# A change to a kernel

A Trainium2 kernel in Tile for eight cores. Each change is traced through the code before it is run; then its result is given, and at the end why.

## The inputs

From the reference program:

~~~python
D_MODEL = 1024
BATCH = 1
SEQ = 2048
DEPTH = 1
CHUNK = 64
GMLP_BLOCK = 128
SB_QBLOCK = 128
MIX_WIDTH = D_MODEL
WIDTH_A = MIX_WIDTH // 2
WIDTH_B = MIX_WIDTH - WIDTH_A
HEAD_DIM = 64
HEADS_A = WIDTH_A // HEAD_DIM
HEADS_B = WIDTH_B // HEAD_DIM
IN_WIDTH = 3 * WIDTH_A + 4 * WIDTH_B
DEEPNORM_ALPHA = (2 * DEPTH) ** 0.25
DEEPNORM_BETA = (8 * DEPTH) ** -0.25
LN_EPS = 1e-5
kernel_name = "hybrid_gmlp_stickbreaking_deepnorm_adaln"
_first_inputs = setup_float32
_narrow_inputs = setup_float32
_drawn_inputs = setup_float32
def setup_float32(seed: int = 0) -> dict:
    key = jax.random.key(0)
    ks = jax.random.split(key, 12)
    f32 = jnp.float32
    x = jax.random.normal(ks[0], (BATCH, SEQ, D_MODEL), f32)
    c = jax.random.normal(ks[1], (BATCH, D_MODEL), f32)
    w_ada = jax.random.normal(ks[2], (DEPTH, D_MODEL, 3 * D_MODEL), f32) * (0.1 * D_MODEL ** -0.5)
    b_ada = jax.random.normal(ks[3], (DEPTH, 3 * D_MODEL), f32) * 0.02
    w_in = jax.random.normal(ks[4], (DEPTH, D_MODEL, IN_WIDTH), f32) * D_MODEL ** -0.5
    ln_v_g = 1.0 + 0.02 * jax.random.normal(ks[5], (DEPTH, WIDTH_A), f32)
    ln_v_b = 0.02 * jax.random.normal(ks[6], (DEPTH, WIDTH_A), f32)
    w_spatial = jax.random.normal(ks[7], (DEPTH, HEADS_A, GMLP_BLOCK, GMLP_BLOCK), f32) * GMLP_BLOCK ** -0.5
    b_spatial = 1.0 + 0.02 * jax.random.normal(ks[8], (DEPTH, HEADS_A, GMLP_BLOCK), f32)
    w_out = jax.random.normal(ks[9], (DEPTH, MIX_WIDTH, D_MODEL), f32) * (MIX_WIDTH ** -0.5 * DEEPNORM_BETA)
    ln_g = 1.0 + 0.02 * jax.random.normal(ks[10], (DEPTH, D_MODEL), f32)
    ln_b = 0.02 * jax.random.normal(ks[11], (DEPTH, D_MODEL), f32)
    return {"x": x, "c": c, "w_ada": w_ada, "b_ada": b_ada, "w_in": w_in,
            "ln_v_g": ln_v_g, "ln_v_b": ln_v_b, "w_spatial": w_spatial, "b_spatial": b_spatial,
            "w_out": w_out, "ln_g": ln_g, "ln_b": ln_b}
def setup_float32(seed=0):
    import zlib
    import numpy as np
    out = dict(_first_inputs(seed))
    spreads = {}
    factors = {'b_ada': 4.771,
     'ln_v_g': 8.0,
     'ln_v_b': 8.0,
     'b_spatial': 8.0,
     'ln_g': 2.923,
     'ln_b': 2.83}
    for name, (base, spread) in spreads.items():
        noise = np.random.default_rng([zlib.crc32(name.encode()), seed]).standard_normal(out[name].shape)
        drawn = base * np.exp(spread * noise) if base else spread * noise
        out[name] = __import__('jax').numpy.asarray(drawn.astype(out[name].dtype))
    for name, factor in factors.items():
        out[name] = (out[name] * factor).astype(out[name].dtype)
    return out
def setup_float32(seed=0):
    out = dict(_narrow_inputs(seed))
    wider = {'ln_v_g': 6.09, 'ln_v_b': 5.61, 'b_spatial': 5.46, 'ln_g': 3.28, 'ln_b': 3.29}
    for name, times in wider.items():
        mean = out[name].mean()
        out[name] = (mean + times * (out[name] - mean)).astype(out[name].dtype)
    return out
def setup_float32(seed=0):
    import zlib
    import numpy as np
    out = dict(_drawn_inputs(seed))
    spreads = {}
    factors = {}
    for name, (base, spread) in spreads.items():
        noise = np.random.default_rng([zlib.crc32(name.encode()), seed]).standard_normal(out[name].shape)
        drawn = base * np.exp(spread * noise) if base else spread * noise
        out[name] = __import__('jax').numpy.asarray(drawn.astype(out[name].dtype))
    for name, factor in factors.items():
        out[name] = (out[name] * factor).astype(out[name].dtype)
    return out
def setup_inputs():
    return {k: jnp.asarray(v).astype(jnp.bfloat16) for k, v in setup_float32(0).items()}
~~~

## The kernel

This version passes the check below.

~~~python
import concourse.bass as bass
import concourse.tile as tile
from concourse import mybir
from concourse.libnrt import PhysicalAddress
from concourse.replica_groups import get_dma_mask_from_physical, logical_to_physical_core_id
BF = mybir.dt.bfloat16
F32 = mybir.dt.float32
I32 = mybir.dt.int32
AF = mybir.ActivationFunctionType
OP = mybir.AluOpType
AX = mybir.AxisListType
ET = mybir.EngineType
CHUNKS = [(0, 512), (512, 512), (1024, 512), (1536, 256), (1792, 256)]
EXCH = [
    (0, 1024, 1, 2, [(0, 0), (0, 64)]),
    (1024, 512, 2, 1, [(1, 0)]),
    (1536, 256, 3, 1, [(1, 64)]),
    (1792, 256, 4, 1, [(1, 96)]),
]
GROUPS = [list(range(8))]
ALPHA = 2.0 ** 0.25
ALPHA_HI = 1.1875
EPS = 1e-5
def input_shard_spec():
    ax = ("core_a", "core_b", "hbm")
    return {
        "w_ada": (None, None, ax),
        "b_ada": (None, ax),
        "ln_v_g": (None, ax),
        "ln_v_b": (None, ax),
        "w_spatial": (None, ax, None, None),
        "b_spatial": (None, ax, None),
    }
def rsqrt(nc, pool, var, n, tag):
    ve = pool.tile([128, n], F32, name=f"ve_{tag}")
    nc.vector.tensor_scalar(ve[:], var, 0.0, EPS, OP.max, OP.add)
    sh = pool.tile([128, n], I32, name=f"sh_{tag}")
    nc.vector.tensor_scalar(sh[:], ve[:].bitcast(I32), 1, None, OP.arith_shift_right)
    y = pool.tile([128, n], F32, name=f"y_{tag}")
    nc.vector.tensor_scalar(y[:].bitcast(I32), sh[:], -1.0, float(0x5F3759DF), OP.mult, OP.add)
    t = pool.tile([128, n], F32, name=f"t_{tag}")
    for _ in range(2):
        nc.vector.tensor_tensor(t[:], y[:], y[:], OP.mult)
        nc.vector.tensor_tensor(t[:], t[:], ve[:], OP.mult)
        nc.vector.tensor_scalar(t[:], t[:], -0.5, 1.5, OP.mult, OP.add)
        nc.vector.tensor_tensor(y[:], y[:], t[:], OP.mult)
    return y
def to_rank0(tc, cc, sem, dst, src):
    for arm in tc.SwitchCoreId([ET.Pool]):
        me = arm.logical % 8
        phys = [logical_to_physical_core_id(arm.logical - me + r, arm.node_id_4) for r in range(8)]
        masks = [get_dma_mask_from_physical(p, phys[0]) for p in phys]
        pa = PhysicalAddress.from_phys(phys[0], node_id=arm.node_id_4)
        cc.remote_dma(dst[:, me, :], src, remote_sem=sem, pid=pa.pnc, routing_id=pa.rid, dma_engine_mask=masks[me])
        if me == 0:
            cc.wait_inc(sem, sum(m.bit_count() for m in masks), acquire=[dst])
def kernel(tc: tile.TileContext, ins: dict, outs: list) -> None:
    nc = tc.nc
    with (
        tc.sbuf_pool(name="const", bufs=1) as cp,
        tc.sbuf_pool(name="work", bufs=3) as wp,
        tc.psum_pool(name="ps", bufs=1) as pp,
        tc.manual_schedule(engines={ET.PE, ET.Activation, ET.DVE, ET.SP}),
    ):
        body(tc, nc, ins, outs, cp, wp, pp)
def body(tc, nc, ins, outs, cp, wp, pp):
    out = outs[0]
    mm = nc.tensor.matmul
    dve = nc.vector
    act = nc.scalar
    x = ins["x"][0]
    w_in = ins["w_in"][0]
    w_out = ins["w_out"][0]
    early = tc.sbuf_pool(name="early", bufs=1)
    ep = early.__enter__()
    crow = cp.tile([8, 128], BF, name="crow")
    bada = cp.tile([3, 128], BF, name="bada")
    wada = ep.tile([128, 8, 384], BF, name="wada")
    nc.sync.dma_start(out=crow[:], in_=ins["c"][0].rearrange("(k p) -> k p", p=128))
    nc.sync.dma_start(out=bada[:], in_=ins["b_ada"][0].rearrange("(j p) -> j p", p=128))
    nc.sync.dma_start(out=wada[:], in_=ins["w_ada"][0].rearrange("(k p) n -> p k n", p=128))
    wt = ep.tile([128, 8, 448], BF, name="wt")
    w_in_v = w_in.rearrange("(k p) n -> p k n", p=128)
    def load_w(i, sec):
        return nc.sync.dma_start(out=wt[:, :, i * 64 : (i + 1) * 64], in_=w_in_v[:, :, bass.ds(pid * 64 + sec * 512, 64)])
    xs = ep.tile([128, 16, 1024], BF, name="xs")
    def load_x(t):
        return nc.sync.dma_start(out=xs[:, t : t + 2, :], in_=x[t * 128 : (t + 2) * 128, :].rearrange("(t p) d -> p t d", p=128))
    load_x(0)
    pid = nc.partition_id()
    load_w(0, 3)
    load_w(1, 4)
    load_x(2)
    ident = cp.tile([128, 128], BF, name="ident")
    nc.gpsimd.memset(ident[:], 0.0)
    nc.gpsimd.affine_select(out=ident[:], in_=ident[:], pattern=[[-1, 128]], compare_op=OP.not_equal,
                            fill=1.0, base=0, channel_multiplier=1)
    ones = cp.tile([128, 128], BF, name="ones")
    dve.memset(ones[:], 1.0)
    kT = cp.tile([128, 2048], BF, name="kT")
    qT = cp.tile([128, 2048], BF, name="qT")
    dve.memset(kT[64:128, :], 0.0)
    dve.memset(qT[64:128, :], 0.0)
    vpad = cp.tile([128, 16, 128], BF, name="vpad")
    dve.memset(vpad[:, :, 0:64], 0.0)
    warm = cp.tile([1, 1], F32, name="warm")
    dve.memset(warm[:], 0.0)
    act.activation(warm[:], warm[:], AF.Softplus)
    ptc = pp.tile([128, 8], BF, name="ptc", tag="misc", bufs=1)
    nc.tensor.transpose(ptc[:], crow[:], ident[:8, :8])
    cT = cp.tile([128, 8], BF, name="cT")
    dve.tensor_copy(cT[:], ptc[:])
    pm = pp.tile([128, 3], F32, name="pm", tag="misc", bufs=1)
    for j in range(3):
        mm(pm[:, j : j + 1], bada[:], ident[:3, j : j + 1], start=True, stop=False)
        for k in range(8):
            mm(pm[:, j : j + 1], wada[:, k, j * 128 : (j + 1) * 128], cT[:, k : k + 1], start=False, stop=(k == 7))
    modr = cp.tile([128, 3], F32, name="modr")
    gate_inst = dve.tensor_copy(modr[:], pm[:])
    modall = cp.tile([128, 8, 3], F32, name="modall")
    with tc.collective(replica_groups=GROUPS, shared_outs=[modall[:]], sems=1) as cc:
        inc = cc.remote_dma_broadcast_einops(modall[:], modr[:], remote_sem=cc.sems[0], repeat="R p f -> S p R f")
        cc.wait_inc(cc.sems[0], inc, acquire=[modall[:]])
    modf = modall[:].rearrange("p r f -> p (r f)")
    late_loads = [load_x(4), load_x(6), load_w(4, 0), load_w(5, 1), load_w(6, 5)]
    late_loads += [load_x(8), load_x(10), load_x(12), load_x(14), load_w(2, 2), load_w(3, 6)]
    for ld in late_loads:
        tc.add_manual_dep(ld.ins, gate_inst.ins.name, mybir.DependencyInfo(mybir.DependencyClass.Sync, mybir.DependencyReason.DATA), reason="queue order")
    lnvg = cp.tile([128, 64], BF, name="lnvg")
    lnvb = cp.tile([128, 64], BF, name="lnvb")
    wsp = cp.tile([128, 128], BF, name="wsp")
    bsp = cp.tile([128, 1], BF, name="bsp")
    nc.sync.dma_start(out=lnvg[:], in_=ins["ln_v_g"][0].partition_broadcast(128))
    nc.sync.dma_start(out=lnvb[:], in_=ins["ln_v_b"][0].partition_broadcast(128))
    nc.sync.dma_start(out=wsp[:], in_=ins["w_spatial"][0, 0])
    nc.sync.dma_start(out=bsp[:], in_=ins["b_spatial"][0, 0].rearrange("(p o) -> p o", o=1))
    wo = cp.tile([128, 8, 1024], BF, name="wo")
    nc.sync.dma_start(out=wo[0:64], in_=w_out[0:512, :].rearrange("(h p) n -> p h n", p=64))
    nc.sync.dma_start(out=wo[64:128], in_=w_out[512:1024, :].rearrange("(h p) n -> p h n", p=64))
    xr = cp.tile([128, 2, 1024], BF, name="xr")
    for q0, n, _, nsub, slots in EXCH:
        j, p0 = slots[0]
        nc.sync.dma_start(out=xr[p0 : p0 + n // 8, j, :], in_=x[bass.ds(pid * (n // 8) + q0, n // 8), :])
    lns = {}
    for G in (2, 4):
        P, NW = 128 // G, 1024 // G
        for nm in ("ln_g", "ln_b"):
            dst = lns[nm, G] = cp.tile([128, NW], BF, name=f"{nm}{G}")
            for g in range(G):
                nc.sync.dma_start(out=dst[g * P : (g + 1) * P, :], in_=ins[nm][0, g * NW : (g + 1) * NW].partition_broadcast(P))
    cs = cp.tile([128, 16, 128], BF, name="cs")
    nc.gpsimd.memset(cs[:, :, 0:64], 0.0)
    nc.gpsimd.memset(cs[:, :, 64:128], 1.0)
    for b in (64, 96):
        v = cs[:, :, b : b + 32]
        nc.gpsimd.affine_select(out=v, in_=v, pattern=[[1, 16], [-1, 32]], compare_op=OP.is_gt, fill=0.0, base=0, channel_multiplier=0)
    for b in (64, 96):
        v = kT[b : b + 16, :].rearrange("p (t f) -> p t f", f=128)
        nc.gpsimd.affine_select(out=v, in_=v, pattern=[[-1, 16], [0, 128]], compare_op=OP.not_equal,
                                fill=-1.0, base=0, channel_multiplier=1)
    tri = cp.tile([128, 128], BF, name="tri")
    nc.gpsimd.memset(tri[:], -1.0)
    nc.gpsimd.affine_select(out=tri[:], in_=tri[:], pattern=[[-1, 128]], compare_op=OP.is_ge,
                            fill=0.0, base=0, channel_multiplier=1)
    neg = cp.tile([128, 128], BF, name="neg")
    nc.gpsimd.memset(neg[:], 0.0)
    nc.gpsimd.affine_select(out=neg[:], in_=neg[:], pattern=[[1, 128]], compare_op=OP.is_gt,
                            fill=-1.0e30, base=0, channel_multiplier=-1)
    onesc = cp.tile([128, 128], BF, name="onesc")
    nc.gpsimd.memset(onesc[:], 1.0 / 128.0)
    ida = []
    for i, val in enumerate((ALPHA_HI, ALPHA - ALPHA_HI)):
        a = cp.tile([128, 128], BF, name=f"ida{i}")
        nc.gpsimd.tensor_scalar(a[:], ident[:], val, None, OP.mult)
        ida.append(a)
    pairs = {}
    for G in (2, 4):
        pr = pairs[G] = cp.tile([128, 128], F32, name=f"pair{G}")
        nc.gpsimd.memset(pr[:], 0.0)
        for g in range(1 - G, G):
            nc.gpsimd.affine_select(out=pr[:], in_=pr[:], pattern=[[-1, 128]], compare_op=OP.not_equal,
                                    fill=1.0 / G, base=g * (128 // G), channel_multiplier=1)
    xT = cp.tile([128, 8, 2048], BF, name="xT")
    def tr(t):
        px = pp.tile([128, 8, 128], BF, name="px", tag="px", bufs=2)
        for k in range(8):
            nc.tensor.transpose(px[:, k, :], xs[:, t, k * 128 : (k + 1) * 128], ident[:])
        dst = xT[:, :, t * 128 : (t + 1) * 128]
        if t == 3:
            dve.tensor_copy(dst[:, 0:5, :], px[:, 0:5, :])
            act.copy(dst[:, 5:8, :], px[:, 5:8, :])
        elif t % 2 == 0 or t >= 4:
            dve.tensor_copy(dst, px[:])
        else:
            act.copy(dst, px[:])
    for t in range(4):
        tr(t)
    shT = cp.tile([128, 8], BF, name="shT")
    sc1 = cp.tile([128, 8], F32, name="sc1")
    dve.tensor_scalar(sc1[:], modf[:, 8:16], 1.0, None, OP.add)
    dve.tensor_copy(shT[:], modf[:, 0:8])
    ws = cp.tile([128, 8, 448], BF, name="ws")
    def scale_w(lo, hi, eng):
        for k in range(8):
            eng.tensor_scalar(ws[:, k, lo:hi], wt[:, k, lo:hi], sc1[:, k : k + 1], None, OP.mult)
    scale_w(0, 128, dve)
    colb = cp.tile([128, 2], F32, name="colb")
    def col_bias(g, f):
        pb = pp.tile([128, 1], F32, name="pb", tag="pp", bufs=2)
        for k in range(8):
            mm(pb[:], wt[:, k, g * 128 : (g + 1) * 128], shT[:, k : k + 1], start=(k == 0), stop=(k == 7))
        dve.tensor_copy(colb[:, g : g + 1], pb[:])
    zs = cp.tile([128, 2048], BF, name="zs")
    ug = cp.tile([128, 16, 128], BF, name="ug")
    fill = []
    L = {}
    def add(cost, f):
        fill.append((cost, f))
    def unit_col(c, g):
        cols = slice(c * 512, (c + 1) * 512)
        p = [None]
        def step(k):
            def f():
                if k == 0:
                    p[0] = pp.tile([128, 512], F32, name="pcol", tag="pp", bufs=2)
                mm(p[0][:], ws[:, k, g * 128 : (g + 1) * 128], xT[:, k, cols], start=(k == 0), stop=(k == 7))
                if k == 7:
                    L["col", g, c] = True
                    if g == 0:
                        dve.tensor_scalar(qT[0:64, cols], p[0][0:64, :], colb[0:64, 0:1], 0.125, OP.add, OP.mult)
                        dve.tensor_scalar(kT[0:64, cols], p[0][64:128, :], colb[64:128, 0:1], None, OP.add)
                    else:
                        dve.tensor_scalar(zs[:, cols], p[0][:], colb[:, 1:2], 0.5, OP.add, OP.mult)
            return f
        for k in range(8):
            add(512, step(k))
    rowb = cp.tile([128, 192], BF, name="rowb")
    def unit_row(t):
        p = [None]
        def step(j, k):
            def f():
                if j == 0 and k == 0:
                    p[0] = pp.tile([128, 2, 192], F32, name="prow", tag="pp", bufs=2)
                mm(p[0][:, j, :], xT[:, k, (t + j) * 128 : (t + j + 1) * 128], ws[:, k, 256:448], start=(k == 0), stop=False)
                if k == 7:
                    mm(p[0][:, j, :], onesc[:], rowb[:], start=False, stop=True)
                    if j == 1:
                        dve.tensor_copy(ug[:, t : t + 2, :], p[0][:, :, 0:128])
                        dve.tensor_copy(vpad[:, t : t + 2, 64:128], p[0][:, :, 128:192])
            return f
        for j in range(2):
            for k in range(8):
                add(192, step(j, k))
    shB = ep.tile([128, 8, 128], BF, name="shB")
    def bias_rows():
        pbr = pp.tile([128, 192], F32, name="pbr", tag="pp", bufs=2)
        for k in range(8):
            mm(pbr[:], shB[:, k, :], wt[:, k, 256:448], start=(k == 0), stop=(k == 7))
        dve.tensor_copy(rowb[:], pbr[:])
    def bias_z():
        col_bias(1, None)
    lp = [None]
    def gate_diag():
        dg = L["dg"] = ep.tile([128, 8, 128], BF, name="dg")
        for j in range(8):
            dve.tensor_scalar(dg[:, j, :], ident[:], modf[:, 16 + j : 17 + j], None, OP.mult)
    gb = L["gb"] = cp.tile([128, 1024], BF, name="gb")
    def gate_rows(n):
        pg = pp.tile([128, 512], F32, name="pg", tag=("misc", "pc")[n], bufs=1)
        mm(pg[:], ones[:], L["dg"][:, n * 4 : n * 4 + 4, :], start=True, stop=True)
        dve.tensor_scalar(gb[:, n * 512 : (n + 1) * 512], pg[:], 1.0, None, OP.add)
    def late_loads2():
        early.__exit__(None, None, None)
        late = tc.sbuf_pool(name="late", bufs=1, reuse_waits="tile")
        lp[0] = late.__enter__()
        L["pool"] = late
        L.update(wog=wo, xr=xr)
    def scale_wo(i):
        h, s = i // 2, slice((i % 2) * 512, (i % 2) * 512 + 512)
        dve.tensor_tensor(wo[:, h, s], wo[:, h, s], L["gb"][:, s], OP.mult)
    mixT = cp.tile([128, 2048], BF, name="mixT")
    def gmlp_a():
        l = lp[0]
        act.activation(ug[:, :, 64:128], ug[:, :, 64:128], AF.Gelu_apprx_tanh)
        act.activation(ug[:, :, 0:64], ug[:, :, 0:64], AF.Gelu_apprx_tanh)
    def gmlp_stats():
        l = lp[0]
        va = ug[:, :, 64:128]
        st = l.tile([128, 2, 16], F32, name="st")
        sqf = l.tile([128, 16, 64], F32, name="sqf")
        dve.tensor_reduce(st[:, 0, :], va, AX.X, OP.add)
        dve.tensor_tensor(sqf[:], va, va, OP.mult)
        dve.tensor_reduce(st[:, 1, :], sqf[:], AX.X, OP.add)
        stall = l.tile([128, 8, 32], F32, name="stall")
        with tc.collective(replica_groups=GROUPS, shared_outs=[stall[:]], sems=1) as cc:
            inc = cc.remote_dma_broadcast_einops(stall[:], st[:].rearrange("p a b -> p (a b)"), remote_sem=cc.sems[0],
                                                 repeat="R p f -> S p R f")
            cc.wait_inc(cc.sems[0], inc, acquire=[stall[:]])
        nc.gpsimd.memset(wsp[0:64, 64:128], 0.0)
        bspf = l.tile([128, 1], F32, name="bspf")
        nc.gpsimd.tensor_copy(bspf[:], bsp[:])
        L["bspf"] = bspf
        L["wspT"] = l.tile([128, 128], BF, name="wspT")
        L["pgate"] = l.tile([128, 16, 64], BF, name="pgate")
        L["stall"] = stall
    def gmlp_b():
        l = lp[0]
        stall = L["stall"]
        va = ug[:, :, 64:128]
        tot = l.tile([128, 32], F32, name="tot")
        dve.tensor_reduce(tot[:], stall[:].rearrange("p r f -> p f r"), AX.X, OP.add)
        dve.tensor_scalar(tot[:], tot[:], 1.0 / 512.0, None, OP.mult)
        mu = tot[:, 0:16]
        var = l.tile([128, 16], F32, name="var")
        dve.tensor_tensor(var[:], mu, mu, OP.mult)
        dve.tensor_tensor(var[:], tot[:, 16:32], var[:], OP.subtract)
        rstd = rsqrt(nc, l, var[:], 16, "v")
        L["vst"] = (mu, rstd)
        L["vh"] = l.tile([128, 16, 64], F32, name="vh")
        L["vhb"] = l.tile([128, 16, 64], BF, name="vhb")
    def gmlp_v(step):
        vh, vhb = L["vh"], L["vhb"]
        mu, rstd = L["vst"]
        B3 = [128, 16, 64]
        if step == 0:
            dve.tensor_tensor(vh[:], ug[:, :, 64:128], mu.unsqueeze(2).to_broadcast(B3), OP.subtract)
        elif step == 1:
            dve.tensor_tensor(vhb[:], vh[:], rstd[:].unsqueeze(2).to_broadcast(B3), OP.mult)
        elif step == 2:
            dve.tensor_tensor(vhb[:], vhb[:], lnvg[:].unsqueeze(1).to_broadcast(B3), OP.mult)
        else:
            dve.tensor_tensor(vhb[:], vhb[:], lnvb[:].unsqueeze(1).to_broadcast(B3), OP.add)
    def gmlp_w():
        pw = pp.tile([128, 128], BF, name="pw", tag="px", bufs=2)
        nc.tensor.transpose(pw[:], wsp[:], ident[:])
        dve.tensor_copy(L["wspT"][:], pw[:])
    def gmlp_mix(h):
        pg_ = L["pgate"]
        pmx = pp.tile([128, 8, 64], F32, name="pmx", tag="px", bufs=2)
        mm(pmx[:], L["wspT"][:], L["vhb"][:, h * 8 : (h + 1) * 8, :], start=True, stop=True)
        dve.scalar_tensor_tensor(pg_[:, h * 8 : (h + 1) * 8, :], pmx[:], L["bspf"][:], ug[:, h * 8 : (h + 1) * 8, 0:64],
                                 OP.add, OP.mult)
    def gmlp_t(h):
        pg_ = L["pgate"]
        pt = pp.tile([64, 8, 128], BF, name="pt", tag="px", bufs=2)
        for j in range(8):
            nc.tensor.transpose(pt[:, j, :], pg_[:, h * 8 + j, :], ident[:])
        cols = slice(h * 1024, (h + 1) * 1024)
        dve.tensor_tensor(mixT[0:64, cols], pt[:].rearrange("p a b -> p (a b)"), zs[0:64, cols], OP.mult)
    def silu(c):
        cols = slice(c * 512, (c + 1) * 512)
        th = wp.tile([128, 512], F32, name="th", bufs=4)
        act.activation(th[:], zs[:, cols], AF.Tanh)
        dve.scalar_tensor_tensor(zs[:, cols], th[:], 1.0, zs[:, cols], OP.add, OP.mult)
    col_bias(0, None)
    unit_col(0, 0)
    for _, f in fill:
        f()
    fill.clear()
    gate_diag()
    for G in (2, 4):
        nc.gpsimd.tensor_scalar(lns["ln_g", G][:], lns["ln_g", G][:], 1.0 / 16.0, None, OP.mult)
    def weave(*units):
        lists = []
        for u in units:
            n = len(fill)
            u()
            lists.append(fill[n:])
            del fill[n:]
        items = [((i + 0.5) / len(l), j, e) for j, l in enumerate(lists) for i, e in enumerate(l)]
        fill.extend(e for *_, e in sorted(items, key=lambda z: z[:2]))
    def unit_tr(lo, hi):
        for t in range(lo, hi):
            add(1024, lambda t=t: tr(t))
    unit_tr(4, 8)
    add(512, lambda: gate_rows(0))
    add(512, lambda: gate_rows(1))
    add(0, lambda: dve.tensor_copy(shB[:], shT[:].unsqueeze(2).to_broadcast([128, 8, 128])))
    unit_col(1, 0)
    add(0, lambda: scale_w(256, 448, dve))
    unit_tr(8, 10)
    add(1536, bias_rows)
    weave(lambda: unit_tr(10, 12), lambda: [unit_row(t) for t in (0, 2)])
    unit_col(2, 0)
    weave(lambda: unit_tr(12, 16), lambda: [unit_row(t) for t in (4, 6)])
    unit_col(3, 0)
    add(0, lambda: scale_w(128, 256, dve))
    for t in range(8, 16, 2):
        unit_row(t)
    add(0, bias_z)
    add(0, late_loads2)
    add(0, gmlp_a)
    unit_col(0, 1)
    add(0, gmlp_stats)
    for c in (1, 2):
        unit_col(c, 1)
    add(0, gmlp_b)
    unit_col(3, 1)
    total = sum(c for c, _ in fill)
    sps = {}
    pcs = {}
    def colsum(c, t, first, last):
        off = max(0, t - 4 * c) * 128
        if first:
            pcs[c] = pp.tile([128, 512], F32, name="pc", tag=("pc", "misc")[c % 2], bufs=1)
        mm(pcs[c][:, off:], cs[:, t, :], sps[c, t][:], start=first, stop=last)
        if last:
            pc = pcs[c]
            cols = slice(c * 512, (c + 1) * 512)
            dve.tensor_copy(qT[64:96, cols], pc[64:96, :])
            hi = wp.tile([128, 512], BF, name="hi", bufs=2)
            dve.tensor_copy(hi[96:128, :], pc[96:128, :])
            dve.tensor_tensor(qT[96:128, cols], pc[96:128, :], hi[96:128, :], OP.subtract)
    def order(c):
        return [*range(4 * c, 4 * c + 4), *range(0, 4 * c)]
    blocks = [(c, t) for c in range(4) for t in order(c)]
    done = 0.0
    pend = []
    nwo = 0
    for i, (c, t) in enumerate(blocks):
        if t == 4 * c:
            slack = 1500
            while ("col", 0, c) not in L or slack > 0:
                slack -= 0 if ("col", 0, c) not in L else fill[0][0]
                cost, f = fill.pop(0)
                f()
                done += cost
        off = max(0, t - 4 * c) * 128
        pz = pp.tile([128, 512], F32, name="pzA", tag="pz", bufs=2)
        diag = t >= 4 * c
        mm(pz[:, off:], kT[:, t * 128 : (t + 1) * 128], qT[:, c * 512 + off : (c + 1) * 512], start=True, stop=not diag)
        if diag:
            mm(pz[:, off : off + 128], ident[:], neg[:], start=False, stop=True)
        sp = cp.tile([128, 512 - off], BF, name=f"sp_{c}_{t}")
        sps[c, t] = sp
        act.activation(sp[:], pz[:, off:], AF.Softplus)
        pend.append((c, t, t == 4 * c, t == order(c)[-1]))
        goal = total * (i + 1) / len(blocks)
        while fill and done < goal:
            cost, f = fill.pop(0)
            f()
            done += cost
        if i >= 20 and nwo < 16:
            scale_wo(nwo)
            nwo += 1
        if len(pend) > 3:
            colsum(*pend.pop(0))
    for _, f in fill:
        f()
    for p in pend:
        colsum(*p)
    while nwo < 16:
        scale_wo(nwo)
        nwo += 1
    gmlp_w()
    recvs, ys, ydst = [], [], []
    base = 0
    xTf = xT[:].rearrange("p a b -> p (a b)")
    for e, (q0, n, _, nsub, _) in enumerate(EXCH):
        NW = n // 8 * 1024 // 128
        recvs.append(lp[0].tile([128, 8, n // 8], BF, name=f"recv{e}"))
        ys.append(lp[0].tile([128, NW], BF, name=f"y{e}"))
        ydst.append(xTf[:, base : base + 8 * NW].rearrange("p (r n) -> p r n", r=8))
        base += 8 * NW
    cc_ = tc.collective(replica_groups=GROUPS, shared_outs=[*(r[:] for r in recvs), *ydst], sems=2 * len(EXCH))
    cc = cc_.__enter__()
    def a2a(e):
        q0, n = EXCH[e][:2]
        src = mixT[:, q0 : q0 + n].rearrange("p (s f) -> p s f", s=8)
        inc = cc.remote_dma_broadcast_einops(recvs[e][:], src, remote_sem=cc.sems[e], rearrange="R p S f -> S p R f")
        cc.wait_inc(cc.sems[e], inc, acquire=[recvs[e][:]])
    def av(k, t, w, off, first, last):
        q0, n = CHUNKS[k]
        if first:
            L["po", k] = pp.tile([128, 512], F32, name="po", tag=("pc", "misc")[k % 2], bufs=1)
        po = L["po", k]
        mm(po[:, off:n], vpad[:, t, :], w[:, off:n], start=first, stop=last)
        if last:
            cols = slice(q0, q0 + n)
            dve.tensor_tensor(mixT[64:128, cols], po[64:128, 0:n], zs[64:128, cols], OP.mult)
            for e, ex in enumerate(EXCH):
                if ex[2] == k and e > 0:
                    a2a(e)
    pys = {}
    def dims(e):
        sb = EXCH[e][1] // 8 // EXCH[e][3]
        G = 128 // sb
        return sb, G, 1024 // G
    def residual(e, u=0):
        sb, G, NW = dims(e)
        j, p0 = EXCH[e][4][u]
        py = pys[e, u] = pp.tile([128, 512], F32, name="py", tag="px", bufs=2)
        for i in range(2):
            for g in range(G):
                mm(py[g * sb : (g + 1) * sb, 0:NW], ida[i][:, p0 : p0 + sb], xr[:, j, g * NW : (g + 1) * NW], start=(i == 0), stop=False)
    def outproj(e, u=0):
        sb, G, NW = dims(e)
        py = pys[e, u]
        l = lp[0]
        for h in range(8):
            for g in range(G):
                mm(py[g * sb : (g + 1) * sb, 0:NW], recvs[e][:, h, u * sb : (u + 1) * sb], wo[:, h, g * NW : (g + 1) * NW],
                   start=False, stop=(h == 7))
        bst = l.tile([128, 6], F32, name=f"bst{e}{u}")
        if u == 0:
            L["mv", e] = l.tile([128, EXCH[e][3], 2], F32, name=f"mv{e}")
        mv = L["mv", e][:, u, :]
        dve.bn_stats(bst[:], py[:, 0:NW])
        dve.bn_aggr(mv, bst[:])
        dve.scalar_tensor_tensor(mv[:, 1:2], mv[:, 0:1], mv[:, 0:1], mv[:, 1:2], OP.mult, OP.add)
    def norm(e):
        sb, G, NW = dims(e)
        U = EXCH[e][3]
        l = lp[0]
        ps = pp.tile([128, 2 * U], F32, name="pst", tag="pz", bufs=2)
        mm(ps[:], pairs[G][:], L["mv", e][:].rearrange("p a b -> p (a b)"), start=True, stop=True)
        me = l.tile([128, U, 2], F32, name=f"me{e}")
        dve.tensor_copy(me[:].rearrange("p a b -> p (a b)"), ps[:])
        nv = l.tile([128, U], F32, name=f"nv{e}")
        sh = l.tile([128, U], I32, name=f"sh{e}")
        rs = l.tile([128, U], F32, name=f"rs{e}")
        b = l.tile([128, U], F32, name=f"b{e}")
        mu, ex2 = me[:, :, 0], me[:, :, 1]
        t1 = l.tile([128, U, NW], F32, name=f"t1{e}")
        dve.tensor_tensor(nv[:], mu, mu, OP.mult)
        dve.scalar_tensor_tensor(t1[:, 0, :], pys[e, 0][:, 0:NW], me[:, 0, 0:1], lns["ln_g", G][:], OP.subtract, OP.mult)
        dve.tensor_tensor(nv[:], nv[:], ex2, OP.subtract)
        if U > 1:
            dve.scalar_tensor_tensor(t1[:, 1, :], pys[e, 1][:, 0:NW], me[:, 1, 0:1], lns["ln_g", G][:], OP.subtract, OP.mult)
        dve.tensor_scalar(nv[:], nv[:], 0.0, EPS, OP.min, OP.subtract)
        dve.tensor_scalar(sh[:], nv[:].bitcast(I32), 0x7FFFFFFF, 1, OP.bitwise_and, OP.logical_shift_right)
        dve.tensor_scalar(rs[:].bitcast(I32), sh[:], -1.0, float(0x5F3759DF), OP.mult, OP.add)
        for c3 in (3.0, 12.0):
            if U == 1:
                dve.scalar_tensor_tensor(b[:], rs[:], rs[:], nv[:], OP.mult, OP.mult)
            else:
                dve.tensor_tensor(b[:], rs[:], rs[:], OP.mult)
                dve.tensor_tensor(b[:], b[:], nv[:], OP.mult)
            dve.scalar_tensor_tensor(rs[:], b[:], c3, rs[:], OP.add, OP.mult)
        for u in range(U):
            dve.scalar_tensor_tensor(ys[e][:, u * NW : (u + 1) * NW], t1[:, u, :], rs[:, u : u + 1], lns["ln_b", G][:], OP.mult, OP.add)
    def send(e):
        q0, n, _, nsub, _ = EXCH[e]
        sb, G, NW = dims(e)
        to_rank0(tc, cc, cc.sems[len(EXCH) + e], ydst[e], ys[e][:])
        rows = out[0, q0 : q0 + n, :].rearrange("(r u p) n -> u p r n", r=8, u=nsub)
        for u in range(nsub):
            for g in range(G):
                nc.sync.dma_start(out=rows[u, :, :, g * NW : (g + 1) * NW], in_=ydst[e][g * sb : (g + 1) * sb, :, u * NW : (u + 1) * NW])
    def order_k(k):
        q0, n = CHUNKS[k]
        d = q0 // 128
        return [*range(d, d + n // 128), *range(0, d)]
    bl = [(k, t) for k in range(len(CHUNKS)) for t in order_k(k)]
    events = {0: [lambda: silu(0), lambda: gmlp_v(0)], 1: [lambda: silu(1), lambda: gmlp_v(1)],
              2: [lambda: silu(2), lambda: gmlp_v(2), lambda: gmlp_v(3)], 3: [lambda: silu(3)],
              11: [lambda: gmlp_mix(0)], 12: [lambda: gmlp_mix(1)], 14: [lambda: gmlp_t(0)], 15: [lambda: gmlp_t(1), lambda: a2a(0)],
              18: [lambda: residual(0, 0), lambda: residual(0, 1)], 19: [lambda: outproj(0, 0)], 20: [lambda: outproj(0, 1)],
              26: [lambda: norm(0), lambda: send(0)],
              32: [lambda: residual(1), lambda: outproj(1)], 40: [lambda: norm(1), lambda: send(1), lambda: residual(2)],
              46: [lambda: outproj(2)], 50: [lambda: residual(3)]}
    pend = []
    for i, (k, t) in enumerate(bl):
        q0, n = CHUNKS[k]
        c, cc0 = q0 // 512, q0 % 512
        off = max(0, t * 128 - q0)
        offc = max(0, t - 4 * c) * 128
        diag = t * 128 >= q0
        pz = pp.tile([128, 512], F32, name="pzB", tag=("pz", "pp")[i % 2], bufs=2)
        mm(pz[:, off:n], kT[:, t * 128 : (t + 1) * 128], qT[:, q0 + off : q0 + n], start=True, stop=False)
        mm(pz[:, off:n], tri[:], sps[c, t][:, cc0 + off - offc : cc0 + n - offc], start=False, stop=not diag)
        if diag:
            mm(pz[:, off : off + 128], ident[:], neg[:], start=False, stop=True)
        w = wp.tile([128, 512], BF, name="w", bufs=4)
        act.activation(w[:, off:n], pz[:, off:n], AF.Exp)
        pend.append((k, t, w, off, t * 128 == q0, t == order_k(k)[-1]))
        if len(pend) > 3:
            av(*pend.pop(0))
        for e in events.get(i, ()):
            e()
    for a in pend:
        av(*a)
    norm(2)
    send(2)
    outproj(3)
    norm(3)
    send(3)
    cc_.__exit__(None, None, None)
    L["pool"].__exit__(None, None, None)
~~~

## The check

Each version is built for the chip and then run in the instruction-level simulator with its race detector on. The run must end, and the outputs must be finite and agree with the reference within bounds. A version can fail by a data race, a semaphore race, a deadlock, NaN or inf, wrong values, a read of memory that it has not written, or a refusal by the build. The simulator fills memory that was never written with NaN and refuses most reads of bytes that still belong to an earlier tile. Tile gives a tile its slot at its first write; tiles of one tag take their slots in the order in which the code first writes them, while other ready work may be reordered; a deadlock over slots is found when the kernel is built.

## Change 1, to the kernel above

~~~diff
--- before.py
+++ after.py
@@ -83,14 +83,12 @@
     w_in_v = w_in.rearrange("(k p) n -> p k n", p=128)
     def load_w(i, sec):
         return nc.sync.dma_start(out=wt[:, :, i * 64 : (i + 1) * 64], in_=w_in_v[:, :, bass.ds(pid * 64 + sec * 512, 64)])
-    xs = ep.tile([128, 16, 1024], BF, name="xs")
-    def load_x(t):
-        return nc.sync.dma_start(out=xs[:, t : t + 2, :], in_=x[t * 128 : (t + 2) * 128, :].rearrange("(t p) d -> p t d", p=128))
-    load_x(0)
     pid = nc.partition_id()
+    xown = ep.tile([128, 2, 1024], BF, name="xown")
+    for c in range(4):
+        nc.sync.dma_start(out=xown[(c % 2) * 64 : (c % 2) * 64 + 64, c // 2, :], in_=x[bass.ds(pid * 64 + c * 512, 64), :])
     load_w(0, 3)
     load_w(1, 4)
-    load_x(2)
     ident = cp.tile([128, 128], BF, name="ident")
     nc.gpsimd.memset(ident[:], 0.0)
     nc.gpsimd.affine_select(out=ident[:], in_=ident[:], pattern=[[-1, 128]], compare_op=OP.not_equal,
@@ -116,14 +114,37 @@
         for k in range(8):
             mm(pm[:, j : j + 1], wada[:, k, j * 128 : (j + 1) * 128], cT[:, k : k + 1], start=False, stop=(k == 7))
     modr = cp.tile([128, 3], F32, name="modr")
-    gate_inst = dve.tensor_copy(modr[:], pm[:])
+    dve.tensor_copy(modr[:], pm[:])
     modall = cp.tile([128, 8, 3], F32, name="modall")
-    with tc.collective(replica_groups=GROUPS, shared_outs=[modall[:]], sems=1) as cc:
-        inc = cc.remote_dma_broadcast_einops(modall[:], modr[:], remote_sem=cc.sems[0], repeat="R p f -> S p R f")
-        cc.wait_inc(cc.sems[0], inc, acquire=[modall[:]])
     modf = modall[:].rearrange("p r f -> p (r f)")
-    late_loads = [load_x(4), load_x(6), load_w(4, 0), load_w(5, 1), load_w(6, 5)]
-    late_loads += [load_x(8), load_x(10), load_x(12), load_x(14), load_w(2, 2), load_w(3, 6)]
+    xT = cp.tile([128, 4, 8, 512], BF, name="xT")
+    ccx_ = tc.collective(replica_groups=GROUPS, shared_outs=[modall[:], xT[:]], sems=5)
+    ccx = ccx_.__enter__()
+    inc = ccx.remote_dma_broadcast_einops(modall[:], modr[:], remote_sem=ccx.sems[4], repeat="R p f -> S p R f")
+    ccx.wait_inc(ccx.sems[4], inc, acquire=[modall[:]])
+    def tr(T):
+        px = pp.tile([128, 8, 128], BF, name="px", tag="px", bufs=2)
+        for k in range(8):
+            nc.tensor.transpose(px[:, k, :], xown[:, T, k * 128 : (k + 1) * 128], ident[:])
+        last = None
+        for j in range(2):
+            c = 2 * T + j
+            mine = ep.tile([128, 8, 64], BF, name=f"xmine{c}")
+            if j == 0:
+                last = dve.tensor_copy(mine[:], px[:, :, 0:64])
+            else:
+                act.copy(mine[:], px[:, :, 64:128])
+            inc = ccx.remote_dma_broadcast_einops(xT[:, c], mine[:].rearrange("p a b -> p (a b)"), remote_sem=ccx.sems[c],
+                                                  repeat="R p f -> S p R f")
+            ccx.wait_inc(ccx.sems[c], inc, acquire=[xT[:, c]])
+        return last
+    def xcols(c, k):
+        return xT[:, c, :, k * 64 : (k + 1) * 64]
+    def xrows(t, k):
+        j = (t % 4) * 2
+        return xT[:, t // 4, j : j + 2, k * 64 : (k + 1) * 64]
+    gate_inst = tr(0)
+    late_loads = [load_w(4, 0), load_w(5, 1), load_w(6, 5), load_w(2, 2), load_w(3, 6)]
     for ld in late_loads:
         tc.add_manual_dep(ld.ins, gate_inst.ins.name, mybir.DependencyInfo(mybir.DependencyClass.Sync, mybir.DependencyReason.DATA), reason="queue order")
     lnvg = cp.tile([128, 64], BF, name="lnvg")
@@ -166,8 +187,6 @@
     nc.gpsimd.memset(neg[:], 0.0)
     nc.gpsimd.affine_select(out=neg[:], in_=neg[:], pattern=[[1, 128]], compare_op=OP.is_gt,
                             fill=-1.0e30, base=0, channel_multiplier=-1)
-    onesc = cp.tile([128, 128], BF, name="onesc")
-    nc.gpsimd.memset(onesc[:], 1.0 / 128.0)
     ida = []
     for i, val in enumerate((ALPHA_HI, ALPHA - ALPHA_HI)):
         a = cp.tile([128, 128], BF, name=f"ida{i}")
@@ -180,21 +199,9 @@
         for g in range(1 - G, G):
             nc.gpsimd.affine_select(out=pr[:], in_=pr[:], pattern=[[-1, 128]], compare_op=OP.not_equal,
                                     fill=1.0 / G, base=g * (128 // G), channel_multiplier=1)
-    xT = cp.tile([128, 8, 2048], BF, name="xT")
-    def tr(t):
-        px = pp.tile([128, 8, 128], BF, name="px", tag="px", bufs=2)
-        for k in range(8):
-            nc.tensor.transpose(px[:, k, :], xs[:, t, k * 128 : (k + 1) * 128], ident[:])
-        dst = xT[:, :, t * 128 : (t + 1) * 128]
-        if t == 3:
-            dve.tensor_copy(dst[:, 0:5, :], px[:, 0:5, :])
-            act.copy(dst[:, 5:8, :], px[:, 5:8, :])
-        elif t % 2 == 0 or t >= 4:
-            dve.tensor_copy(dst, px[:])
-        else:
-            act.copy(dst, px[:])
-    for t in range(4):
-        tr(t)
+    warmp = pp.tile([128, 512], F32, name="warmp", tag="pc", bufs=1)
+    for k in range(8):
+        mm(warmp[:, 0:384], ones[:], wada[:, k, :], start=True, stop=True)
     shT = cp.tile([128, 8], BF, name="shT")
     sc1 = cp.tile([128, 8], F32, name="sc1")
     dve.tensor_scalar(sc1[:], modf[:, 8:16], 1.0, None, OP.add)
@@ -223,7 +230,7 @@
             def f():
                 if k == 0:
                     p[0] = pp.tile([128, 512], F32, name="pcol", tag="pp", bufs=2)
-                mm(p[0][:], ws[:, k, g * 128 : (g + 1) * 128], xT[:, k, cols], start=(k == 0), stop=(k == 7))
+                mm(p[0][:], ws[:, k, g * 128 : (g + 1) * 128], xcols(c, k), start=(k == 0), stop=(k == 7))
                 if k == 7:
                     L["col", g, c] = True
                     if g == 0:
@@ -234,19 +241,19 @@
             return f
         for k in range(8):
             add(512, step(k))
-    rowb = cp.tile([128, 192], BF, name="rowb")
+    rowb = cp.tile([128, 192], F32, name="rowb")
     def unit_row(t):
         p = [None]
         def step(j, k):
             def f():
                 if j == 0 and k == 0:
                     p[0] = pp.tile([128, 2, 192], F32, name="prow", tag="pp", bufs=2)
-                mm(p[0][:, j, :], xT[:, k, (t + j) * 128 : (t + j + 1) * 128], ws[:, k, 256:448], start=(k == 0), stop=False)
+                mm(p[0][:, j, :], xrows(t + j, k), ws[:, k, 256:448], start=(k == 0), stop=(k == 7))
                 if k == 7:
-                    mm(p[0][:, j, :], onesc[:], rowb[:], start=False, stop=True)
                     if j == 1:
-                        dve.tensor_copy(ug[:, t : t + 2, :], p[0][:, :, 0:128])
-                        dve.tensor_copy(vpad[:, t : t + 2, 64:128], p[0][:, :, 128:192])
+                        rb = rowb[:].unsqueeze(1)
+                        dve.tensor_tensor(ug[:, t : t + 2, :], p[0][:, :, 0:128], rb[:, :, 0:128].to_broadcast([128, 2, 128]), OP.add)
+                        dve.tensor_tensor(vpad[:, t : t + 2, 64:128], p[0][:, :, 128:192], rb[:, :, 128:192].to_broadcast([128, 2, 64]), OP.add)
             return f
         for j in range(2):
             for k in range(8):
@@ -360,30 +367,19 @@
     gate_diag()
     for G in (2, 4):
         nc.gpsimd.tensor_scalar(lns["ln_g", G][:], lns["ln_g", G][:], 1.0 / 16.0, None, OP.mult)
-    def weave(*units):
-        lists = []
-        for u in units:
-            n = len(fill)
-            u()
-            lists.append(fill[n:])
-            del fill[n:]
-        items = [((i + 0.5) / len(l), j, e) for j, l in enumerate(lists) for i, e in enumerate(l)]
-        fill.extend(e for *_, e in sorted(items, key=lambda z: z[:2]))
-    def unit_tr(lo, hi):
-        for t in range(lo, hi):
-            add(1024, lambda t=t: tr(t))
-    unit_tr(4, 8)
+    add(1024, lambda: tr(1))
+    add(0, lambda: ccx_.__exit__(None, None, None))
+    unit_col(1, 0)
     add(512, lambda: gate_rows(0))
     add(512, lambda: gate_rows(1))
+    unit_col(2, 0)
     add(0, lambda: dve.tensor_copy(shB[:], shT[:].unsqueeze(2).to_broadcast([128, 8, 128])))
-    unit_col(1, 0)
     add(0, lambda: scale_w(256, 448, dve))
-    unit_tr(8, 10)
     add(1536, bias_rows)
-    weave(lambda: unit_tr(10, 12), lambda: [unit_row(t) for t in (0, 2)])
-    unit_col(2, 0)
-    weave(lambda: unit_tr(12, 16), lambda: [unit_row(t) for t in (4, 6)])
+    for t in (0, 2, 4):
+        unit_row(t)
     unit_col(3, 0)
+    unit_row(6)
     add(0, lambda: scale_w(128, 256, dve))
     for t in range(8, 16, 2):
         unit_row(t)
@@ -455,7 +451,7 @@
     gmlp_w()
     recvs, ys, ydst = [], [], []
     base = 0
-    xTf = xT[:].rearrange("p a b -> p (a b)")
+    xTf = xT[:].rearrange("p a b c -> p (a b c)")
     for e, (q0, n, _, nsub, _) in enumerate(EXCH):
         NW = n // 8 * 1024 // 128
         recvs.append(lp[0].tile([128, 8, n // 8], BF, name=f"recv{e}"))
@@ -556,9 +552,9 @@
               2: [lambda: silu(2), lambda: gmlp_v(2), lambda: gmlp_v(3)], 3: [lambda: silu(3)],
               11: [lambda: gmlp_mix(0)], 12: [lambda: gmlp_mix(1)], 14: [lambda: gmlp_t(0)], 15: [lambda: gmlp_t(1), lambda: a2a(0)],
               18: [lambda: residual(0, 0), lambda: residual(0, 1)], 19: [lambda: outproj(0, 0)], 20: [lambda: outproj(0, 1)],
-              26: [lambda: norm(0), lambda: send(0)],
-              32: [lambda: residual(1), lambda: outproj(1)], 40: [lambda: norm(1), lambda: send(1), lambda: residual(2)],
-              46: [lambda: outproj(2)], 50: [lambda: residual(3)]}
+              23: [lambda: norm(0), lambda: send(0)],
+              32: [lambda: residual(1), lambda: outproj(1)], 36: [lambda: norm(1)], 41: [lambda: send(1)],
+              49: [lambda: residual(2), lambda: outproj(2)], 51: [lambda: residual(3)]}
     pend = []
     for i, (k, t) in enumerate(bl):
         q0, n = CHUNKS[k]
~~~

### Trace

1. The hunks, in order.
 - `xs` and `load_x` go. `xown` [128,2,1024] is loaded by four DMAs at rows `pid * 64 + c * 512`.
 - `xT` becomes [128,4,8,512]. One collective `ccx` with five semaphores carries `modall` and `xT`. `tr(T)` transposes the core's own rows, copies them to `xmine{c}` and broadcasts them. `xcols` and `xrows` are new views, and `gate_inst` is now a DVE copy in `tr(0)`.
 - `onesc` goes. `warmp` takes tag "pc".
 - `unit_col` and `unit_row` read the views. `rowb` becomes F32 and is added on DVE.
 - `fill` is reordered: `tr(1)`, the `ccx` exit, `unit_col(1, 0)`, then the gate rows.
 - `xTf` is rearranged from four dims.
 - `norm`, `send`, `residual` and `outproj` move to other event indices.

2. Does `xown` hold every row that `tr` reads? For c=0..3 the destinations are (partitions 0:64, slot 0), (64:128, 0), (0:64, 1), (64:128, 1). All 128 partitions of both slots are written. The largest row is 7*64+1536+63 = 2047, inside x. `pid` is assigned before the first use.

3. Layout of the exchange. `px[:, k, r]` holds feature k*128+p of own row r, with r 0:64 for c=2T and 64:128 for c=2T+1. `mine` is [128,8,64], flat index k*64+f. The repeat pattern puts sender R at `xT[:, c, R, :]`, as `modr` goes to `modall[:, R, :]`. `xcols(c,k)` reads [128,8,64] at R*64+f, which is sequence column c*512+R*64+f: 512 columns for `pcol`. `xrows` for t=5 gives c=1, j=2: R=2,3, rows 512+128..255, which is row tile 5. For t=15 it gives c=3, R=6,7. The order is right.

4. Are the operands legal? The moving view has two free dims and 512 columns. The stationary view `xT[:, t // 4, j : j + 2, ...]` is [128,2,64] with an outer step of 512. The SBUF page of the Trainium skill describes an operand as one start address with step/count pairs, partitions from dim 0 alone. This view keeps dim 0 as partitions and names 128 columns, so it fits. Whether fast weight load wants a single step the skill does not settle; a refusal remains a small risk.

5. PSUM access in `tr`: DVE reads `px[:, :, 0:64]` and ACT reads `px[:, :, 64:128]` of one 2 KiB bank. Could they collide? Both belong to one tile, and Tile's bank tracking serializes same-bank pairs of two engines within a tensor. The semaphores come from Tile, so the two reads are ordered.

6. Semaphores. `modall` uses sems[4]; c=0..3 use sems[0..3]. Each has one broadcast and one `wait_inc` for its whole count, so no second increment source can meet a wait. `ccx` exits after `tr(1)`, when all five waits are written, and before `gmlp_stats` opens its collective. `xT` has no earlier accesses before the remote writes. Readers of `xT[:, c]` follow `acquire=[xT[:, c]]`.

7. Can the cores block each other? PE runs ptc, pm, `tr(0)`, warm matmuls, `col_bias(0)`, `unit_col(0,0)`, `tr(1)`. `tr(0)` needs only `ident` and `xown`. `xown` sits on SP ahead of the late loads, which wait on `gate_inst`, the DVE copy of `mine` for c=0. That copy needs none of those late loads. `unit_col(0,0)` waits on chunk 0 from all cores, each sent before that core waits for it. `tr(1)` then takes the second `px` slot. No cycle appears.

8. Tag "pc", bufs=1: `warmp`, then `pg` of `gate_rows(1)`, then `pcs[0]`. If `gate_rows(1)` came between the first and last `colsum` of c=0, PE would wait for a slot that later PE work must free. Where is it popped? Costs: 1024 + 4096 + 1024 (gates) + 4096 + 1536 + 9216 + 4096 + 3072 + 12288 + 16384 = 56832. There are 4+8+12+16 = 40 blocks, so each adds 1420.8.
 - i=0: slack 1500 pops `tr(1)`, the exit and one step; done = 1536, past goal 1420.8.
 - i=1: goal 2841.6, done 3072. i=2: goal 4262.4, done 4608.
 - i=3: goal 5683.2. The last step gives 5120, `gate_rows(0)` gives 5632, still below, so `gate_rows(1)` is popped too and done = 6144.
 
 `colsum(0, 0, ...)` runs in the same i=3, but after the fill loop, because `len(pend) > 3` is tested last. Thus `pg` precedes `pcs[0]`, by a margin of 51. "misc" is first needed again for c=1 at i=7. The slot suspicion closes on these numbers.

9. Later starts of c. At i=4 `("col", 0, 1)` was set at done 5120. `unit_col(2,0)` ends at 10240, before i=12; `unit_col(3,0)` ends at 25088, against goal 34099 at i=23. Row units come after `bias_rows`, so `rowb` is written first, and after `scale_w(256, 448)`. `late_loads2` closes `early` after every read of `wt`, `shB`, `dg` and `xmine` has been written.

10. Row bias: `shB` repeats shT over 128 columns, so `pbr` rows are all equal. The old `onesc` product averaged equal rows; the new DVE add gives the same sum from F32. Each add has one PSUM input, and the writes go to SBUF. `stop=(k == 7)` closes each group; the j=0 group ends before j=1 starts, so its cleared bits in the bank do no harm. `onesc` has no remaining reader in the hunks.

11. `xTf`: 4*8*512 = 16384 elements, and 8n summed over EXCH is 8*2048 = 16384. The writes into it belong to `cc_`, opened after the last `unit_col` was written.

12. Events. Chunks end at bl index 3, 11, 23, 37, 53, with the last `av` three later: 14, 26, 40. `a2a(0)` at 15 precedes `outproj` at 19 and 20; `norm(0)` at 23 follows. `a2a(1)` at 26 precedes 32, and `norm(1)` at 36 follows. `a2a(2)` at 40 precedes `outproj(2)` at 49. In tag px, py(0,0) and py(0,1) end at 23 and py1 at 36; residual(2) and residual(3) then hold the two slots. `send(0)` now precedes `a2a(1)` on Pool: rank 0 waits there for y0 of all cores, which needs only `a2a(0)`. No cycle.

13. Weighing: the riskiest new access is `gate_rows(1)` on "pc", closed by 5632 < 5683.2 and the position of the `colsum` line; next is the two-dim stationary view. No step found a fault, so a pass is forecast.

Verdict before the run: it passes the check (chance of passing: 83 in 100).

### Result

The version was refused by the build.

~~~text
AssertionError: matmul: the stationary operand (lhsT) lowers to [[16384, 128], [512, 2], [1, 64]], which must be a [K, M] pattern with exactly one free dimension (got 3 dims including the partition dim); slice or rearrange lhsT so its free dims merge (the compiler back end: "RHS AP can only have one free dimension")
~~~

## Trying a fix

The message refuses a stationary operand that lowers to [[16384, 128], [512, 2], [1, 64]]. Partition step 16384 is 4 * 8 * 512, one row of the new `xT`; step 512 with count 2 is the pair `j : j + 2`; 64 is the slice of k. That is `xrows(t, k)`, which `unit_row` passes as lhsT. The two senders' runs of 64 lie 512 elements apart, so they cannot merge into one free dimension. The changed `mm` line with `xrows(t + j, k)` sets it off; step 4 took the view for legal. A repair must give each stationary load one run. Two matmuls, one per sender, into output partitions 0:64 and 64:128 do so and leave the exchange alone, as `outproj` already does with `sb` = 64. `xcols` is only a moving operand, and no other printed lhsT has split runs.

~~~diff
--- before.py
+++ after.py
@@ -141,7 +141,6 @@
     def xcols(c, k):
         return xT[:, c, :, k * 64 : (k + 1) * 64]
-    def xrows(t, k):
-        j = (t % 4) * 2
-        return xT[:, t // 4, j : j + 2, k * 64 : (k + 1) * 64]
+    def xrows(t, k, h):
+        return xT[:, t // 4, (t % 4) * 2 + h, k * 64 : (k + 1) * 64]
     gate_inst = tr(0)
     late_loads = [load_w(4, 0), load_w(5, 1), load_w(6, 5), load_w(2, 2), load_w(3, 6)]
@@ -249,5 +248,6 @@
                 if j == 0 and k == 0:
                     p[0] = pp.tile([128, 2, 192], F32, name="prow", tag="pp", bufs=2)
-                mm(p[0][:, j, :], xrows(t + j, k), ws[:, k, 256:448], start=(k == 0), stop=(k == 7))
+                for h in range(2):
+                    mm(p[0][h * 64 : (h + 1) * 64, j, :], xrows(t + j, k, h), ws[:, k, 256:448], start=(k == 0), stop=(k == 7))
                 if k == 7:
                     if j == 1:
~~~

Each lhsT becomes [128, 64] with one free dimension, and half h lands on its own 64 rows of `prow`. The halves lie in different quadrants, so a `start` in one clears no bits of the other; j=0 ends before j=1 starts in both. The entries and costs of `fill` stay, so the margin of step 8 holds, and no space is added. The remaining risk is a fault of the exchange that the refusal hid, or the split moving view of `xcols`; a pass is likely. Chance of passing: 84 in 100.

The patched version passed the check.

The pass confirms that two stationary loads of 64 columns, one per sender, are accepted and that the rest of the change, exchange included, runs clean; it does not test the event moves alone, and the patched version was not run on a chip. The patch cures the fault for the check. It gives up the 128-column load in `unit_row`: 32 matmuls per unit instead of 16. The exchange layout is another place to mend.

## Why change 1 failed

The deciding rule is the build's own: a stationary operand is [K, M] with exactly one free dimension, so its columns must form one run with a single step. Before the change `xT[:, k, (t + j) * 128 : (t + j + 1) * 128]` was one contiguous run of 128 columns. A split shape with two free dimensions is accepted in the moving operand, as `xcols` (eight runs of 64) in the passing patched version shows.

On a chip. The build refuses this version, so no program exists and nothing reaches a chip.

The trace in hindsight. Step 4 went wrong. It formed the right view, "[128,2,64] with an outer step of 512", then closed it with "names 128 columns, so it fits". It took the SBUF page's general start-plus-step/count form as enough for a stationary operand. The TensorE page of the Trainium skill gives fast weight load a single column step, which pointed at the risk, and step 4 left it as "small". In the printed kernel every other stationary operand has one free run, such as `cs[:, t, :]`, `shB[:, k, :]` or `recvs[e][:, h, ...]`, which made `xrows` the sole exception. Step 13 ranked that view second, behind a slot order that had already closed.

Step 12 is wrong that rank 0 waits on Pool in `send(0)`: `cc.wait_inc` only declares that the semaphore will gain a count and by default holds no engine. What waits for y0 of all cores is the later read of `ydst[e]` by the output DMAs on `nc.sync`; the step's conclusion of no cycle is unchanged.

To carry over. When a change re-lays out a buffer that feeds a matmul, write each lhsT view as [step, count] pairs and check that its free dims merge into one; a view with split runs that is fine as rhs is refused as lhsT.
